# A change to a kernel

A Trainium2 kernel in Tile for eight cores. Each change is traced through the code before it is run; then its result is given, and at the end why.

## The inputs

From the reference program:

~~~python
D_MODEL = 1024
BATCH = 1
SEQ = 512
DEPTH = 2
HEAD_DIM = 64
MIX_WIDTH = D_MODEL
FOURIER_WIDTH = MIX_WIDTH // 2
N_HEADS = (MIX_WIDTH - FOURIER_WIDTH) // HEAD_DIM
N_KV_HEADS = 2
KV_GROUP = N_HEADS // N_KV_HEADS
WINDOW = 128
BLOCK = 128
ROPE_THETA = 10000.0
D_FF = 2816
CONV_WIDTH = 3
EPS = 1e-6
Q_COLS = N_HEADS * HEAD_DIM
KV_COLS = N_KV_HEADS * HEAD_DIM
IN_COLS = FOURIER_WIDTH + Q_COLS + 2 * KV_COLS
kernel_name = "hybrid_fourier_swa_convffn_encoder"
_drawn_inputs = setup_float32
def setup_float32(seed: int = 0) -> dict:
    key = jax.random.key(0)
    ks = jax.random.split(key, 16)
    f32 = jnp.float32
    res_scale = (2.0 * DEPTH) ** -0.5
    def nrm(k, shape, scale):
        return jax.random.normal(k, shape, f32) * scale
    return {
        "x": nrm(ks[0], (BATCH, SEQ, D_MODEL), 1.0),
        "norm1": 1.0 + nrm(ks[1], (DEPTH, D_MODEL), 0.02),
        "w_in": nrm(ks[2], (DEPTH, D_MODEL, IN_COLS), D_MODEL ** -0.5),
        "w_fourier": nrm(ks[3], (DEPTH, FOURIER_WIDTH, FOURIER_WIDTH), FOURIER_WIDTH ** -0.5),
        "b_fourier": nrm(ks[4], (DEPTH, FOURIER_WIDTH), 0.02),
        "q_norm": 1.0 + nrm(ks[5], (DEPTH, HEAD_DIM), 0.02),
        "k_norm": 1.0 + nrm(ks[6], (DEPTH, HEAD_DIM), 0.02),
        "sink": nrm(ks[7], (DEPTH, N_HEADS), 0.5),
        "g_fourier_out": 1.0 + nrm(ks[8], (DEPTH, FOURIER_WIDTH), 0.02),
        "g_attn_out": 1.0 + nrm(ks[9], (DEPTH, Q_COLS), 0.02),
        "w_o": nrm(ks[10], (DEPTH, MIX_WIDTH, D_MODEL), MIX_WIDTH ** -0.5 * res_scale),
        "norm2": 1.0 + nrm(ks[11], (DEPTH, D_MODEL), 0.02),
        "w_up": nrm(ks[12], (DEPTH, D_MODEL, 2 * D_FF), D_MODEL ** -0.5),
        "conv_w": nrm(ks[13], (DEPTH, CONV_WIDTH, 2 * D_FF), CONV_WIDTH ** -0.5),
        "conv_b": nrm(ks[14], (DEPTH, 2 * D_FF), 0.02),
        "w_down": nrm(ks[15], (DEPTH, D_FF, D_MODEL), D_FF ** -0.5 * res_scale),
    }
def setup_float32(seed=0):
    import zlib
    import numpy as np
    out = dict(_drawn_inputs(seed))
    spreads = {}
    factors = {'norm1': 3.169,
     'b_fourier': 3.3,
     'q_norm': 6.724,
     'k_norm': 7.362,
     'sink': 8.0,
     'g_fourier_out': 6.714,
     'g_attn_out': 5.834,
     'norm2': 5.515,
     'conv_b': 5.217}
    for name, (base, spread) in spreads.items():
        noise = np.random.default_rng([zlib.crc32(name.encode()), seed]).standard_normal(out[name].shape)
        drawn = base * np.exp(spread * noise) if base else spread * noise
        out[name] = __import__('jax').numpy.asarray(drawn.astype(out[name].dtype))
    for name, factor in factors.items():
        out[name] = (out[name] * factor).astype(out[name].dtype)
    return out
def setup_inputs():
    return {k: jnp.asarray(v).astype(jnp.bfloat16) for k, v in setup_float32(0).items()}
~~~

## The kernel

This version passes the check below.

~~~python
import numpy as np
import ml_dtypes
import concourse.bass as bass
from concourse import mybir
from concourse.libnrt import PhysicalAddress
from concourse.replica_groups import get_dma_mask_from_physical, logical_to_physical_core_id
BF = mybir.dt.bfloat16
HF = mybir.dt.float16
F32 = mybir.dt.float32
I32 = mybir.dt.int32
ACTF = mybir.ActivationFunctionType
ALU = mybir.AluOpType
ALL = ("core_a", "core_b", "hbm")
GROUPS = [list(range(8))]
NEG = -60000.0
CQ = 2.0 ** -20 / 1e-6
HS = (slice(0, 64), slice(64, 128))
def input_shard_spec():
    return {"w_down": (None, ALL, None), "x": (None, ALL, None)}
def _tok(r, f):
    return 64 * r + f
def _consts():
    bf = ml_dtypes.bfloat16
    n = 512
    own = np.array([[_tok(r, f) for f in range(64)] for r in range(8)])
    gtok = np.array([[[_tok(r, 4 * p + g) for g in range(4)] for p in range(16)] for r in range(8)]).reshape(128, 4)
    idx = np.arange(n)
    ang = 2.0 * np.pi * ((idx[:, None] * idx[None, :]) % n) / n
    C = np.cos(ang) / np.sqrt(n)
    S = np.sin(ang) / np.sqrt(n)
    dft = np.stack([C, -S], 0)[:, 0:128].reshape(2, 128, 128, 4).transpose(1, 3, 0, 2).copy()
    dft[:, 1] *= -1.0
    seq = np.zeros((8, 128, 4, 2, 64), np.float32)
    for r in range(8):
        seq[r, :, :, 0, :] = C[gtok][:, :, own[r]]
        seq[r, :, :, 1, :] = S[gtok][:, :, own[r]]
    d = 64
    inv = 1.0 / (10000.0 ** (np.arange(0, d, 2, dtype=np.float32) / d))
    a = own[:, None, :].astype(np.float32) * inv[None, :, None]
    cos = np.cos(a)
    sin = np.sin(a)
    cos64 = np.concatenate([cos, cos], 1)
    sin64 = np.concatenate([-sin, sin], 1)
    rope = np.stack([np.concatenate([cos64, cos64], 1), np.concatenate([sin64, sin64], 1)], 2)
    natural = own.reshape(-1)
    maskT = np.where(np.abs(own[:, :, None] - natural[None, None, :]) <= 128, 0.0, NEG)
    seld = np.zeros((128, 112), np.float32)
    for p in range(128):
        seld[p, 48 + p % 16] = 1.0
    return {
        "seld": seld.astype(bf),
        "dft": dft.reshape(128, -1).astype(np.float16),
        "seq": seq.reshape(8 * 128, 512).astype(np.float16),
        "rope": rope.reshape(8 * 128, 128).astype(np.float32),
        "maskT": maskT.reshape(8 * 64, 512).astype(np.float16),
    }
def kernel(tc, ins, outs):
    nc = tc.nc
    K = {k: nc.inline_tensor(v, name="cst_" + k) for k, v in _consts().items()}
    out = outs[0]
    from contextlib import ExitStack
    with ExitStack() as st:
        cp = st.enter_context(tc.sbuf_pool(name="const", bufs=1))
        wp = st.enter_context(tc.sbuf_pool(name="wts", bufs=1))
        ap = st.enter_context(tc.sbuf_pool(name="act", bufs=1))
        tp = st.enter_context(tc.sbuf_pool(name="tmp", bufs=1))
        tq = st.enter_context(tc.sbuf_pool(name="tmp2", bufs=2))
        pools = {t: st.enter_context(tc.psum_pool(name="ps" + t, bufs=n)) for t, n in (("a", 2), ("t", 4), ("b", 1), ("s", 1))}
        def ct(shape, dt, name):
            return cp.tile(shape, dt, name=name)
        dma = nc.sync.dma_start
        eye = ct([128, 128], BF, "eye")
        nc.gpsimd.memset(eye[:], 1.0)
        nc.gpsimd.affine_select(out=eye[:], in_=eye[:], compare_op=ALU.is_equal, fill=0.0, base=0,
                                pattern=[[-1, 128]], channel_multiplier=1)
        eye = eye[:]
        mats = ct([128, 4, 128], BF, "mats")
        perm, blk64, dupm, swpm = [mats[:, i, :] for i in range(4)]
        ev = eye.rearrange("p (a b c) -> p a b c", a=2, b=2)
        pv4 = perm.rearrange("p (a b c) -> p a b c", a=2, b=2)
        for b_ in range(2):
            nc.gpsimd.tensor_copy(pv4[:, :, b_], ev[:, :, 1 - b_])
        nc.gpsimd.tensor_copy(dupm.rearrange("p (a b) -> p a b", a=2), eye[:, 0:64].unsqueeze(1).to_broadcast([128, 2, 64]))
        nc.gpsimd.tensor_copy(swpm.rearrange("p (a b) -> p a b", a=2), perm[:, 0:64].unsqueeze(1).to_broadcast([128, 2, 64]))
        nc.vector.memset(blk64, 0.0)
        for o in (slice(0, 64), slice(64, 128)):
            nc.vector.memset(blk64[o, o], 1.0 / 64)
        selw = ct([128, 136], HF, "selw")
        nc.vector.memset(selw[:], 0.0)
        for i2 in range(2):
            nc.vector.memset(selw[64 * i2:64 * i2 + 64, 8 + i2:9 + i2], 1.0 / 64)
        bck = ct([128, 4, 128], HF, "bck")
        nc.vector.memset(bck[:], 0.0)
        cmat = ct([128, 5, 128], BF, "cmat")
        one1k, one512, c30, epsm, epsq = [cmat[:, i, :] for i in range(5)]
        hi = float(ml_dtypes.bfloat16(1e-6))
        for ap_, v in ((one1k, 1.0 / 1024), (epsm, 0.0), (epsm[0:1], hi), (epsm[32:33], 1e-6 - hi),
                       (one512, 1.0 / 512), (c30, 2.0 ** -30), (epsq, 0.0), (epsq[0:1], hi * 2.0 ** -20),
                       (epsq[32:33], (1e-6 - hi) * 2.0 ** -20)):
            nc.vector.memset(ap_, v)
        prowq = ct([4, 64], BF, "prowq")
        prow1 = ct([16, 128], BF, "prow1")
        nc.scalar.dma_start(out=prow1[:], in_=ins["norm1"][:, :].rearrange("l (k p) -> (l k) p", p=128))
        xr = ct([64, 1024], BF, "xr")
        dma(out=xr[:], in_=ins["x"][0])
        prow2 = ct([16, 128], BF, "prow2")
        upad = [ct([128, 514], HF, f"upad{i}") for i in range(2)]
        for u_ in upad:
            nc.vector.memset(u_[:], 0.0)
        prow = ct([128, 128], BF, "prow")
        nc.gpsimd.memset(prow[:], 0.0)
        W = [{}, {}]
        for l in range(2):
            W[l]["up"] = wp.tile([128, 8, 2, 352], BF, name=f"wup{l}")
            W[l]["dn"] = wp.tile([128, 3, 1024], BF, name=f"wdn{l}")
        def load_in(l, parts, us=(0, 4)):
            wi = ins["w_in"][l].rearrange("(k p) c -> p k c", p=128)
            res = []
            for nm in parts:
                lo, n = {"kv": (1024, 256), "u": (0, 512), "q": (512, 512)}[nm]
                if nm not in W[l]:
                    W[l][nm] = wp.tile([128, 8, n], BF, name="w" + nm)
                d = 8 if nm == "kv" else 4
                for c in (0,) if nm == "kv" else us:
                    res.append(dma(out=W[l][nm][:, c:c + d, :], in_=wi[:, c:c + d, lo:lo + n]))
            return res
        bfp = [ct([128, 512], BF, f"bfp{l}") for l in range(2)]
        for l in range(2):
            nc.gpsimd.memset(bfp[l][:], 0.0)
        def load_f(l):
            W[l]["f"] = wp.tile([128, 4, 512], BF, name="wf")
            return [dma(out=W[l]["f"][:, m:m + 2], in_=ins["w_fourier"][l].rearrange("(p m) c -> p m c", m=4)[:, m:m + 2])
                    for m in (0, 2)] + [dma(out=bfp[l][0:1, :], in_=ins["b_fourier"][l:l + 1, :])]
        def load_oa(l, hhs=(0, 1)):
            if "oa" not in W[l]:
                W[l]["oa"] = wp.tile([128, 4, 1024], BF, name="woa")
            return [dma(out=W[l]["oa"][64 * hh:64 * hh + 64],
                        in_=ins["w_o"][l, 512 + 256 * hh:768 + 256 * hh, :].rearrange("(i d) c -> d i c", d=64))
                    for hh in hhs]
        def load_of(l, es=(0, 1)):
            if "of" not in W[l]:
                W[l]["of"] = wp.tile([128, 4, 1024], BF, name="wof")
            return [dma(out=W[l]["of"][:, :, 512 * e:512 * e + 512],
                        in_=ins["w_o"][l, 0:512, 512 * e:512 * e + 512].rearrange("(k p) c -> p k c", p=128)) for e in es]
        def load_up(l, gvs=(0, 1), ks_=((0, 8),)):
            wu_ = ins["w_up"][l].rearrange("(k p) f -> p k f", p=128)
            return [dma(out=W[l]["up"][:, k0:k1, gv, :], in_=wu_[:, k0:k1, bass.ds(pid * 352 + 2816 * gv, 352)])
                    for gv in gvs for k0, k1 in ks_]
        def load_dn(l):
            wd_ = ins["w_down"][l]
            return [dma(out=W[l]["dn"][:, 0:2, :], in_=wd_[0:256, :].rearrange("(j p) c -> p j c", p=128)),
                    dma(out=W[l]["dn"][0:96, 2, :], in_=wd_[256:352, :])]
        load_in(0, ["kv"])
        load_in(0, ["q"], (0,))
        dma(out=prowq[0:2, :], in_=ins["q_norm"][:, :])
        dma(out=prowq[2:4, :], in_=ins["k_norm"][:, :])
        sinkb = ct([128, 16], BF, "sinkb")
        sk = ins["sink"].tensor if hasattr(ins["sink"], "tensor") else ins["sink"]
        dma(out=sinkb[:], in_=bass.AP(tensor=sk, offset=0, ap=[[0, 128], [1, 16]]))
        pid = nc.sync.partition_id()
        rope = ct([128, 2, 64], F32, "rope")
        dma(out=rope[:].rearrange("p a b -> p (a b)"), in_=K["rope"][bass.ds(pid * 128, 128), :])
        load_in(0, ["q"], (4,))
        seq = ct([128, 2, 576], HF, "seq")
        kkt = ct([128, 2, 2, 512], HF, "kkt")
        kk = [[kkt[:, l, hh, :] for hh in range(2)] for l in range(2)]
        qq = ct([128, 2, 4, 64], HF, "qq")
        def load_mask(l):
            return [dma(out=kkt[o, l, hh, :], in_=K["maskT"][bass.ds(pid * 64, 64), :])
                    for hh, o in ((0, slice(64, 128)), (1, slice(0, 64)))]
        load_in(0, ["u"])
        load_mask(0)
        dft = ct([128, 4, 2, 128], HF, "dft")
        crow = ct([8, 2, 352], BF, "crow")
        def load_dft():
            r = [dma(out=seq[:, 0, 0:512], in_=K["seq"][bass.ds(pid * 128, 128), :])]
            r += [dma(out=dft[:].rearrange("p a b c -> p (a b c)"), in_=K["dft"][:, :])]
            return r + load_f(0)
        seld = ct([128, 112], BF, "seld")
        eyef = ct([128, 128], F32, "eyef")
        def load_rows():
            d_ = dma
            d_(out=prow[32:40, :], in_=ins["g_fourier_out"][:, :].rearrange("l (k p) -> (l k) p", p=128))
            for hh in range(2):
                d_(out=prow[40:48, 64 * hh:64 * hh + 64],
                   in_=ins["g_attn_out"][:, 256 * hh:256 * hh + 256].rearrange("l (i d) -> l i d", d=64))
            d_(out=prow2[:], in_=ins["norm2"][:, :].rearrange("l (k p) -> (l k) p", p=128))
        def load_rest():
            r = []
            r.append(dma(out=crow[0:6], in_=ins["conv_w"][:, :, :].rearrange("l t (g c) -> (l t) g c", g=2)[:, :, bass.ds(pid * 352, 352)]))
            r.append(dma(out=crow[6:8], in_=ins["conv_b"][:, :].rearrange("l (g c) -> l g c", g=2)[:, :, bass.ds(pid * 352, 352)]))
            return r + load_oa(0) + load_of(0) + load_up(0, (0,))
        ones64 = ct([128, 64], BF, "ones64")
        nc.vector.memset(ones64[:], 1.0)
        dum = ct([128, 4], F32, "dum")
        selb_eye = ct([128, 128], HF, "eyh")
        def psum(shape, dt=F32, tag="a"):
            return pools[tag].tile(shape, dt, name="p" + tag, tag=tag)
        def warm(n, tag="t"):
            pw = psum([128, 512], F32, tag)
            for _ in range(n):
                nc.tensor.matmul(pw[:], eye, mats[:, 0:4, :], start=True, stop=True)
        def gate(d, on=None):
            tc.add_manual_dep(d.ins, (on or cc.last_trigger).ins.name,
                              mybir.DependencyInfo(mybir.DependencyClass.Sync, mybir.DependencyReason.DATA),
                              reason="bulk load after the send")
        def chain(ops):
            for a_, b_ in zip(ops, ops[1:]):
                tc.add_manual_dep(b_.ins, a_.ins.name, mybir.DependencyInfo(
                    mybir.DependencyClass.NoSync, mybir.DependencyReason.SCHED_ONLY), reason="order")
        st.enter_context(tc.manual_schedule(engines={mybir.EngineType.PE, mybir.EngineType.Activation, mybir.EngineType.Pool}))
        nc.scalar.activation(dum[:, 2:3], ones64[:, 0:1], ACTF.Abs_reciprocal_sqrt)
        xT = ap.tile([128, 8, 64], F32, name="xT0")
        xps = []
        for e in (1, 0):
            pt = psum([128, 4, 64], BF)
            for k in range(4):
                nc.tensor.transpose(pt[:, k, :], xr[:, 512 * e + 128 * k:512 * e + 128 * k + 128], eye[0:64, 0:64])
            xps.insert(0, pt)
        for e in range(2):
            nc.vector.tensor_copy(xT[:, 4 * e:4 * e + 4], xps[e][:])
        pn_ = psum([128, 16], BF, "s")
        nc.tensor.transpose(pn_[:], prow1[:], eye[0:16, 0:16])
        par1 = ct([128, 16], F32, "par1")
        nc.vector.tensor_copy(par1[:], pn_[:])
        warm(2)
        nc.gpsimd.tensor_copy(bck[0:8].rearrange("p j (h c) -> p (j h) c", h=2),
                              eye[0:8, 0:8].unsqueeze(2).to_broadcast([8, 8, 64]))
        sinkf = ct([128, 8], F32, "sinkf")
        nsink = ct([128, 8], F32, "nsink")
        par = ct([128, 128], F32, "par")
        cpar = ct([128, 6, 8], F32, "cpar")
        ctab = ct([128, 2, 2, 2, 64], F32, "ctab")
        def params_qk(mid):
            parq = ct([64, 4], BF, "parq")
            pp_ = psum([64, 4], BF, "t")
            nc.tensor.transpose(pp_[:], prowq[:], eye[0:4, 0:4])
            nc.vector.tensor_copy(parq[:], pp_[:])
            mid()
            pq_ = psum([128, 2, 4], F32, "t")
            for a_ in range(2):
                nc.tensor.matmul(pq_[:, a_, :], (dupm, swpm)[a_][0:64, :], parq[:], start=True, stop=True)
            gq = ct([128, 2, 4], F32, "gq")
            nc.vector.tensor_copy(gq[:], pq_[:])
            for l in range(2):
                for qi in (1, 0):
                    for cs in range(2):
                        nc.gpsimd.tensor_scalar(ctab[:, l, qi, cs, :], rope[:, cs, :],
                                                gq[:, cs, 2 * qi + l:2 * qi + l + 1],
                                                (0.125 if qi == 0 else 1.0) * (CQ ** 0.5 if l else 1.0), ALU.mult, ALU.mult)
        def params_sink():
            for i2 in range(2):
                hs = slice(64 * i2, 64 * i2 + 64)
                src = sinkb[hs].rearrange("p (c i) -> p i c", i=2)[:, i2]
                nc.gpsimd.tensor_copy(sinkf[hs], src)
                nc.gpsimd.tensor_scalar(nsink[hs], src, -1.0, None, ALU.mult)
        def params_rest():
            pp_ = psum([128, 128], BF, "t")
            nc.tensor.transpose(pp_[:], prow[:], eye)
            nc.vector.tensor_copy(par[:], pp_[:])
        par2 = ct([128, 16], F32, "par2")
        def params_norm2():
            pp_ = psum([128, 16], BF, "t")
            nc.tensor.transpose(pp_[:], prow2[:], eye[0:16, 0:16])
            nc.vector.tensor_copy(par2[:], pp_[:])
        def params_conv():
            pc_ = psum([128, 6, 8], BF, "t")
            for gv in range(2):
                for j in range(3):
                    sz = 128 if j < 2 else 96
                    nc.tensor.transpose(pc_[0:sz, 3 * gv + j, :], crow[:, gv, 128 * j:128 * j + sz], eye[0:8, 0:8])
            cv_, pv_ = [t_[:].rearrange("p (g j) c -> p g j c", g=2) for t_ in (cpar, pc_)]
            nc.scalar.copy(cv_[:, :, 0:2], pv_[:, :, 0:2])
            nc.scalar.copy(cv_[0:96, :, 2], pv_[0:96, :, 2])
        def newton(pss, out_dt, name):
            v = tp.tile([128, 64], F32, name="nv_" + name)
            y = tp.tile([128, 64], F32, name="ny_" + name)
            z = tp.tile([128, 64], out_dt, name="nz_" + name)
            t = tp.tile([128, 64], F32, name="nt_" + name)
            V = nc.vector
            V.tensor_scalar(y[:].bitcast(I32), pss.bitcast(I32), -0.5, 1597463007.0, ALU.mult, ALU.add)
            for it in range(2):
                V.tensor_tensor(t[:], y[:], y[:], ALU.mult)
                V.scalar_tensor_tensor(t[:], t[:], -0.5, pss, ALU.mult, ALU.mult)
                V.scalar_tensor_tensor((z if it else y)[:], t[:], 1.5, y[:], ALU.add, ALU.mult)
            return z
        def root(pss, out_dt, name):
            z = tp.tile([128, 64], out_dt, name="rz_" + name)
            nc.scalar.activation(z[:], pss, ACTF.Abs_reciprocal_sqrt)
            return z
        def norm(src, nk, ones, g, hname, rs_fn=root, nwarm=0, after=None, each=None, parts=None, pre=None, mid=None, psq=None, first=None, nsum=1):
            sq = tp.tile([128, nk, 64], BF, name="sq" + str(nk))
            xg = tp.tile([128, nk, 64], F32, name="xg" + str(nk))
            pss = psum([128, 2, 64], F32, "s")
            nc.tensor.matmul(pss[:, 0:nsum], epsm, ones64[:].unsqueeze(1).to_broadcast([128, nsum, 64]), start=True, stop=False)
            pre2 = pss[:, 1]
            pss = pss[:, 0]
            parts = parts or ([(0, 4)] if nk == 4 else [(0, 4), (4, 8)])
            for k0, k1 in parts:
                sl, hk = slice(k0, k1), k1 - k0
                nc.scalar.activation(sq[:, sl], psq[:] if psq and k0 else src[:, sl], ACTF.Square)
                xo_ = (nc.gpsimd if nk == 8 and not (psq and k0 == 0) else nc.vector).tensor_tensor(
                    xg[:, sl], src[:, sl], g[:, sl].unsqueeze(2).to_broadcast([128, hk, 64]), ALU.mult)
                if first:
                    chain([first, xo_])
                for k in range(k0, k1):
                    nc.tensor.matmul(pss, ones, sq[:, k, :], start=False, stop=(nsum == 1 and k1 == parts[-1][1] and k == k1 - 1))
            if pre:
                pre()
                pre(pre2)
            if mid:
                mid()
            if nwarm:
                warm(nwarm)
            rs = rs_fn(pss, F32, "n")
            if after:
                after()
            h = ap.tile([128, nk, 64], HF, name=hname)
            hk = nk // 2
            for e in range(2):
                sl = slice(hk * e, hk * e + hk)
                nc.vector.tensor_tensor(h[:, sl], xg[:, sl], rs[:].unsqueeze(1).to_broadcast([128, hk, 64]), ALU.mult)
                if each:
                    each(e, h[:, sl])
            return h
        def dummy(f, col):
            nc.scalar.activation(dum[:, col:col + 1], ones64[:, 0:1], f)
        uvs = [ap.tile([128, 321], BF, name=f"uvs{l}") for l in range(2)]
        uvg = [ap.tile([128, 2, 4, 328], BF, name=f"uvg{l}") for l in range(2)]
        ks = [ap.tile([128, 64], HF, name=f"ks{l}") for l in range(2)]
        hg = [ap.tile([128, 4096], BF, name=f"hg{l}") for l in range(2)]
        def hgp(l, k0, n):
            return hg[l][:, 512 * k0:512 * k0 + 512 * n].rearrange("p (r k f) -> p r k f", r=8, k=n)
        rsg = [ap.tile([128, 8, 64], F32, name=f"rsg{l}") for l in range(2)]
        dp = [ap.tile([128, 2048], BF, name=f"dp{e}") for e in range(2)]
        dg = [ap.tile([128, 2, 2048], BF, name=f"dg{l}") for l in range(2)]
        og = [dg[0][0:64].rearrange("p e c -> p (e c)"), hg[0][0:64]]
        oq = [o[:, 2048 * i:2048 * i + 2048].rearrange("p (r c) -> p r c", r=8) for o in og for i in range(2)]
        shared = [t for l in range(2) for t in (uvg[l][:], kk[l][0][0:64], kk[l][1][64:128], hg[l][:], rsg[l][:], dg[l][:])]
        cc = st.enter_context(tc.collective(replica_groups=GROUPS, shared_outs=shared, sems=25))
        semi = iter(cc.sems)
        def bcast(dst, src, prev=None, hold=False, **kw):
            s, inc, dsts = prev or (next(semi), 0, [])
            inc += cc.remote_dma_broadcast_einops(dst, src, remote_sem=s, **kw)
            dsts = dsts + [dst]
            if not hold:
                cc.wait_inc(s, inc, acquire=dsts)
            return s, inc, dsts
        def split(src):
            xs = [tp.tile([128, 8, 64], BF, name=f"uc{i}") for i in range(2)]
            nc.gpsimd.tensor_copy(xs[0][:], src[:])
            nc.gpsimd.tensor_tensor(xs[1][:], src[:], xs[0][:], ALU.subtract)
            return xs
        for l in range(2):
            w = W[l]
            nc.gpsimd.memset(uvs[l][:, 64:65], 1.0)
            if l == 0:
                h = norm(xT[:], 8, one1k, par1[:, 0:8], "h1", nwarm=2, parts=[(4, 8), (0, 4)], psq=xps[1])
            else:
                h = ap.tile([128, 8, 64], BF, name="h1b")
                sq1 = tp.tile([128, 8, 64], BF, name="sq8")
                dv = []
                for px, sl in pxs:
                    dv.append(nc.vector.tensor_tensor(h[:, sl], px[:], par1[:, 8 + sl.start:8 + sl.stop].unsqueeze(2)
                                            .to_broadcast(list(px[:].shape)), ALU.mult))
                    nc.scalar.activation(sq1[:, sl], px[:], ACTF.Square)
                rsc = tp.tile([128, 1], F32, name="rsc")
                def rms1():
                    psc = psum([128, 1], F32, "s")
                    for hs in HS:
                        nc.tensor.matmul(psc[hs], ones64[:], epsm[:, 0:1], start=True, stop=False)
                    for k in range(8):
                        for hs in HS:
                            nc.tensor.matmul(psc[hs], sq1[:, k, :], one1k[:, 0:1], start=False, stop=(k == 7))
                    nc.scalar.activation(rsc[:], psc[:], ACTF.Abs_reciprocal_sqrt)
            def tok_copy(dst, src):
                if l == 0:
                    return nc.scalar.copy(dst, src)
                return nc.scalar.activation(dst, src, ACTF.Copy, scale=rsc[:])
            sqi, qkss = {}, []
            def eps_sum(tag="s"):
                pss = psum([128, 64], F32, tag)
                nc.tensor.matmul(pss[:], (epsm, epsq)[l], ones64[:], start=True, stop=False)
                for k in range(8 * l):
                    nc.tensor.matmul(pss[:], c30, sq1[:, k, :], start=False, stop=False)
                qkss.append(pss[:])
            def rotate(psx, n, qi, sumw):
                kb = tp.tile([128, n, 64], HF, name=f"kb{n}")
                sq = tp.tile([128, n, 64], (HF, BF)[l], name=f"sqk{n}")
                nc.scalar.copy(kb[:], psx[:])
                nc.scalar.activation(sq[:], psx[:], ACTF.Square, scale=CQ ** 0.5 if l else 1.0)
                t1 = tp.tile([128, n, 64], F32, name=f"t1_{n}")
                t2 = tp.tile([128, n, 64], F32, name=f"t2_{n}")
                cb = [ctab[:, l, qi, cs, :].unsqueeze(1).to_broadcast([128, n, 64]) for cs in range(2)]
                nc.vector.tensor_tensor(t1[:], kb[:], cb[0], ALU.mult)
                def sums():
                    prot = psum([128, n, 64], F32, "t")
                    nc.tensor.matmul(prot[:].rearrange("p a b -> p (a b)"), perm, kb[:].rearrange("p a b -> p (a b)"),
                                     start=True, stop=True)
                    pss = qkss.pop(0)
                    for i in range(n):
                        nc.tensor.matmul(pss, sumw(i), sq[:, i, :], start=False, stop=(i == n - 1))
                    nc.vector.tensor_tensor(t2[:], prot[:], cb[1], ALU.mult)
                    nc.vector.tensor_tensor(t1[:], t1[:], t2[:], ALU.add)
                    return pss
                return t1, sums
            psk = psum([128, 1, 64])
            for k in range(8):
                nc.tensor.matmul(psk[:, 0, :], w["kv"][:, k, 0:128], h[:, k, :], start=(k == 0), stop=(k == 7))
            psv = psum([128, 64], F32, "bt"[l])
            if l:
                eps_sum()
            def v_proj():
                for k in range(8):
                    for hh, hs in enumerate(HS):
                        nc.tensor.matmul(psv[hs], h[:, k, :], w["kv"][:, k, 128 + 64 * hh:192 + 64 * hh],
                                         start=(k == 0), stop=(k == 7))
            if l == 0:
                for hh, o in ((0, slice(64, 128)), (1, slice(0, 64))):
                    nc.gpsimd.tensor_scalar(qq[o, hh], eye[o, o].unsqueeze(1).to_broadcast([64, 4, 64]), -NEG, None, ALU.mult)
                nc.gpsimd.tensor_copy(eyef[:], eye)
                params_qk(v_proj)
            tk, ksums = rotate(psk, 1, 1, lambda i: blk64)
            if l:
                for px, sl in pxs:
                    dv.append(nc.vector.tensor_copy(xT[:, sl], px[:]))
                chain(dv)
                xsp = split(xT)
            def k_chain():
                pssk = ksums()
                rk = root(pssk, F32, "k")
                sqi["k"] = nc.vector.tensor_tensor(ks[l][:], tk[:, 0, :], rk[:], ALU.mult)
                bk = None
                for hh in range(2):
                    hs = slice(64 * hh, 64 * hh + 64)
                    bk = bcast(kk[l][hh][hs, :].rearrange("p (r f) -> p r f", r=8), ks[l][hs, :], prev=bk, hold=(hh == 0),
                               repeat="R p f -> S p R f")
            def q_proj(mid=None):
                psq = psum([128, 4, 64])
                for i in range(4):
                    if i == 2 and mid:
                        mid()
                    for hh in range(2):
                        c0 = 256 * hh + 64 * i
                        for k in range(8):
                            nc.tensor.matmul(psq[64 * hh:64 * hh + 64, i, :], w["q"][:, k, c0:c0 + 64],
                                             h[:, k, :], start=(k == 0), stop=(k == 7))
                return rotate(psq, 4, 0, lambda i: selw[:, 8 - 2 * i:136 - 2 * i])
            def q_sums(qsums, dummy_=True):
                pssq = qsums()
                rq = root(pssq, HF, "q")
                if dummy_:
                    dummy(ACTF.Exp, 3)
                return rq
            def q_out(tq_, rq):
                pbk = psum([128, 4, 64], F32, "t")
                for i in range(4):
                    nc.tensor.matmul(pbk[:, i, :], bck[:, i, :], rq[:], start=True, stop=True)
                for hh in range(2):
                    hs = slice(64 * hh, 64 * hh + 64)
                    nc.vector.tensor_tensor(qq[hs, hh], tq_[hs], pbk[hs], ALU.mult)
            ui = []
            def u_proj(mid=None):
                psu = psum([128, 2, 128], F32, "b")
                for k in range(8):
                    if k == 4 and mid:
                        mid()
                    for e, hs in enumerate(HS):
                        wu = w["ub"][:, k, 256 * e:256 * e + 256] if l else \
                            w["u"][:, k, :].rearrange("p (a b c) -> p b a c", a=2, b=2)[:, e]
                        nc.tensor.matmul(psu[hs], h[:, k, :], wu, start=(k == 0), stop=(k == 7))
                if l:
                    tok_copy(uvs[l][:, 65:321], psu[:].rearrange("p a b -> p (a b)"))
                    dummy(ACTF.Exp, 3)
                else:
                    uc = tp.tile([128, 2, 128], F32, name="uc0")
                    nc.scalar.copy(uc[:], psu[:])
                    nc.gpsimd.tensor_tensor(uvs[l][:, 65:193], uc[:, 0], uc[:, 1], ALU.add)
                    ui.append(nc.gpsimd.tensor_tensor(uvs[l][:, 193:321], uc[:, 0], uc[:, 1], ALU.subtract))
                for e, hs in enumerate(HS):
                    bcast(uvg[l][:, e, :, 0:321], uvs[l][hs], repeat="R (p g) c -> S (R p) g c", sizes={"g": 4})
            if l == 0:
                eps_sum()
                k_chain()
                params_sink()
                nc.gpsimd.tensor_copy(selb_eye[:], eye)
                tok_copy(uvs[l][:, 0:64], psv[:])
                for d in load_dft():
                    gate(d, sqi["k"])
                load_rows()
                warm(2)
                tq_, qsums = q_proj()
                warm(1)
                eps_sum()
                rq = q_sums(qsums)
                warm(1)
                q_out(tq_, rq)
                u_proj()
            else:
                v_proj()
                k_chain()
                for d in load_of(1, (0,)):
                    gate(d, sqi["k"])
                tq_, qsums = q_proj()
                def q_mid():
                    eps_sum("t")
                    rqs.append(q_sums(qsums, dummy_=False))
                    rms1()
                    tok_copy(uvs[l][:, 0:64], psv[:])
                rqs = []
                u_proj(q_mid)
                q_out(tq_, rqs[0])
            def dft_seq(e):
                if e == 0:
                    psz.extend(psum([128, 2, 128], F32, t_) for t_ in "bs")
                for c, uses in list(enumerate((((0, 0), (2, 0)), ((1, 2), (3, 0)), ((0, 0), (2, 2)), ((1, 1), (3, 1)))))[2 * e:2 * e + 2]:
                    for g in range(4):
                        tabs = (seq[:, 0, 128 * g:128 * g + 128], seq[:, :, 128 * g + 64:128 * g + 128],
                                seq[:, 1, 64 + 128 * g:192 + 128 * g])
                        for m, t_ in uses:
                            nc.tensor.matmul(psz[m // 2][:, m % 2, :], uvg[l][:, e, g, 65 + 128 * (c - 2 * e):193 + 128 * (c - 2 * e)], tabs[t_],
                                             start=(c == 0 and g == 0 and m % 2 == 0), stop=(c == 3 and g == 3 and m % 2 == 1))
                if e:
                    for i in range(2):
                        z_ = (nc.vector.tensor_copy if i == 0 else nc.scalar.copy)(zt[:, 2 * i:2 * i + 2], psz[i][:])
            psz = []
            zt = tp.tile([128, 4, 128], HF, name="zt")
            def dft_feat():
                psf = psum([128, 4, 64], F32, "b")
                for m in range(4):
                    for cs in range(2):
                        nc.tensor.matmul(psf[:, m, :], dft[:, m, cs, :], zt[:, m, 64 * cs:64 * cs + 64],
                                         start=(cs == 0), stop=(cs == 1))
                fb = tp.tile([128, 4, 64], HF, name="fb")
                nc.vector.tensor_copy(fb[:], psf[:])
                return fb
            mx = tp.tile([128, 4], F32, name="mx")
            mf = tp.tile([128, 4], F32, name="mf")
            es = tp.tile([128, 4], F32, name="es")
            ps_ = tp.tile([128, 4], F32, name="psum_")
            den = tp.tile([128, 4], F32, name="den")
            pS, P, PT, nm = [], [], [], []
            def scores(ix):
                hh, p = ix // 2, ix % 2
                pS.append(psum([128, 512], F32, "aatt"[ix]))
                nc.tensor.matmul(pS[ix][:], qq[:, hh, 2 * p:2 * p + 2, :], kk[l][hh], start=True, stop=True)
                cs_ = slice(ix, ix + 1)
                nm.append([nc.vector.tensor_reduce(mx[:, cs_], pS[ix][:], mybir.AxisListType.X, ALU.max),
                           nc.vector.scalar_tensor_tensor(mf[:, cs_], mx[:, cs_], -1.0, nsink[:, 4 * l + ix:4 * l + ix + 1],
                                                          ALU.mult, ALU.min)])
            def expo(ix):
                P.append(tp.tile([128, 512], BF, name=f"P{ix}"))
                nc.scalar.activation(P[ix][:], pS[ix][:], ACTF.Exp, bias=mf[:, ix:ix + 1], accum_out=ps_[:, ix:ix + 1])
            def turn(ix):
                pt_ = psum([128, 4, 128], BF, "t")
                for g in range(4):
                    nc.tensor.transpose(pt_[:, g, :], P[ix][:].rearrange("p (q g) -> p g q", g=4)[:, g], eye)
                PT.append(tp.tile([128, 4, 128], BF, name=f"PT{ix}"))
                (nc.scalar.copy if ix == 3 - l else nc.vector.tensor_copy)(PT[ix][:], pt_[:])
            for ix in range(4):
                scores(ix)
            if l == 1:
                for d in load_of(1, (1,)) + load_up(1, (0,), ((4, 8),)) + load_up(1, (1,)) + load_dn(1):
                    gate(d)
            if l == 0:
                for d in load_rest():
                    gate(d, ui[0])
                nc.scalar.activation(seq[:, 1, 64:576], seq[:, 0, 0:512], ACTF.Copy, scale=-1.0)
            chain([nm[0][0], nm[0][1], nm[1][0], nm[1][1], nm[2][0], nm[2][1], nm[3][0], nm[3][1]])
            if l == 0:
                warm(5)
            else:
                dft_seq(0)
            for ix in range(4):
                expo(ix)
            nc.vector.tensor_tensor(es[:], sinkf[:, 4 * l:4 * l + 4], mf[:], ALU.add)
            def sink():
                nc.vector.tensor_tensor(den[:], ps_[:], es[:], ALU.add)
                nc.vector.reciprocal(den[:], den[:])
            if l == 0:
                nc.scalar.activation(es[:], es[:], ACTF.Exp)
                sink()
            turn(0)
            if l == 0:
                dft_seq(0)
                turn(1)
            dft_seq(1)
            for ix in range(2 - l, 4):
                turn(ix)
            if l:
                nc.scalar.activation(es[:], es[:], ACTF.Exp)
            dummy(ACTF.Abs_reciprocal_sqrt, 2)
            fb = dft_feat()
            if l:
                sink()
            if l == 0:
                params_rest()
                params_norm2()
            psf_ = {}
            for k0 in (0, 4):
                psf_[k0] = psum([128, 4, 64], F32, "t")
            def residual(k0):
                k1, pso = k0 + 4, psf_[k0]
                if l == 0:
                    for k in range(k0, k1):
                        nc.tensor.matmul(pso[:, k - k0, :], xr[:, 128 * k:128 * k + 128], eye[0:64, 0:64],
                                         start=(k == k0), stop=False)
                else:
                    for i, xp in enumerate(xsp):
                        nc.tensor.matmul(pso[:], eye, xp[:, k0:k1], start=(i == 0), stop=False)
            pY = psum([128, 2, 2, 65], F32, "a")
            for hh in range(2):
                for p in range(2):
                    for g in range(4):
                        nc.tensor.matmul(pY[:, p, hh, :], PT[2 * hh + p][:, g, :],
                                         uvg[l][:, hh, g, 0:65],
                                         start=(g == 0 and hh == 0 and p == 0),
                                         stop=(g == 3 and hh == 1 and p == 1))
            residual(0)
            psy = psum([128, 4, 64], F32, "b")
            for m in range(4):
                nc.tensor.matmul(psy[:, m, :], bfp[l][:, 128 * m:128 * m + 128], ones64[:], start=True, stop=False)
                for c in range(4):
                    nc.tensor.matmul(psy[:, m, :], w["f"][:, c, 128 * m:128 * m + 128], fb[:, c, :],
                                     start=False, stop=(c == 3))
            yq = tp.tile([128, 2, 2, 64], HF, name="yq")
            nc.vector.tensor_tensor(yq[:], pY[:, :, :, 0:64], den[:].rearrange("q (hh p) -> q p hh", p=2).unsqueeze(3).to_broadcast([128, 2, 2, 64]), ALU.mult)
            yas = []
            for c in range(2):
                ya = psum([128, 4, 64], HF, "t")
                for p in range(2):
                    nc.tensor.transpose(ya[:, 2 * p:2 * p + 2, :].rearrange("p a b -> p (a b)"),
                                        yq[:, p].rearrange("q h d -> q (h d)"), selb_eye[:])
                yas.append(ya)
            residual(4)
            yan = ap.tile([128, 4, 64], HF, name="yan")
            yo = nc.vector.tensor_tensor(yan[:], yas[1][:], par[:, 40 + 4 * l:44 + 4 * l].unsqueeze(2).to_broadcast([128, 4, 64]),
                                    ALU.mult)
            sqa = tp.tile([128, 4, 64], BF, name="sqa")
            sa = []
            def attn_sq(pss=None):
                if pss is None:
                    nc.scalar.activation(sqa[:], yas[0][:], ACTF.Square)
                    return
                sa.append(pss)
                for k in range(4):
                    nc.tensor.matmul(pss, one512, sqa[:, k, :], start=False, stop=(k == 3))
            yfn = norm(psy[:], 4, one512, par[:, 32 + 4 * l:36 + 4 * l], "yfn", pre=attn_sq, first=yo, nsum=2)
            ra = root(sa[0], F32, "a")
            x2 = ap.tile([128, 8, 64], F32, name="x2")
            ta = tp.tile([128, 8, 64], F32, name="ta")
            psa = []
            for e in range(2):
                pso = psum([128, 4, 64], F32, "a")
                for m in range(4):
                    for c in range(4):
                        m0 = 512 * e + 128 * m
                        nc.tensor.matmul(pso[:, m, :], w["oa"][:, c, m0:m0 + 128], yan[:, c, :],
                                         start=(c == 0), stop=(c == 3))
                psa.append(pso)
            for e in range(2):
                sl = slice(4 * e, 4 * e + 4)
                nc.vector.tensor_tensor(ta[:, sl], psa[e][:], ra[:].unsqueeze(1).to_broadcast([128, 4, 64]), ALU.mult)
            sq2 = tp.tile([128, 8, 64], BF, name="sq8")
            hx = ap.tile([128, 8, 64], BF, name="hx")
            pss2 = psum([128, 64], F32, "s")
            g2 = par2[:, 8 * l:8 * l + 8]
            dv = []
            for e in range(2):
                sl = slice(4 * e, 4 * e + 4)
                pso = psf_[4 * e]
                for m in range(4):
                    for c in range(4):
                        m0 = 512 * e + 128 * m
                        nc.tensor.matmul(pso[:, m, :], w["of"][:, c, m0:m0 + 128], yfn[:, c, :],
                                         start=False, stop=(c == 3 and m == 3))
                dv.append(nc.vector.tensor_tensor(x2[:, sl], ta[:, sl], pso[:], ALU.add))
                for k0, n in (((0, 2), (2, 2)), ((4, 4),))[e]:
                    sk_ = slice(k0, k0 + n)
                    dv.append(nc.vector.tensor_tensor(hx[:, sk_], x2[:, sk_], g2[:, sk_].unsqueeze(2).to_broadcast([128, n, 64]),
                                                      ALU.mult))
                    bcast(hgp(l, k0, n), hx[:, sk_], repeat="R p k f -> S p R k f")
                if l == 0 and e == 0:
                    gate(load_up(0, (1,), ((0, 4),))[0], dv[-1])
                nc.scalar.activation(sq2[:, sl], x2[:, sl], ACTF.Square)
            chain(dv)
            nc.tensor.matmul(pss2[:], epsm, ones64[:], start=True, stop=False)
            for k in range(8):
                nc.tensor.matmul(pss2[:], one1k, sq2[:, k, :], start=False, stop=(k == 7))
            rs2 = tp.tile([128, 64], F32, name="rs2")
            rso = nc.scalar.activation(rs2[:], pss2[:], ACTF.Abs_reciprocal_sqrt)
            if l == 0:
                gate(load_up(0, (1,), ((4, 8),))[0], rso)
            bcast(rsg[l][:], rs2[:], repeat="R p f -> S p R f")
            if l == 0:
                x2s = split(x2)
            dummy(ACTF.Silu, 0)
            if l == 0:
                params_conv()
            if l == 0:
                for d in load_dn(0) + [dma(out=seld[:], in_=K["seld"][:, :])] + load_in(1, ["kv", "q", "u"]) + load_mask(1) + load_f(1) + load_up(1, (0,), ((0, 4),)):
                    gate(d)
            tiles = [(0, 0), (1, 0), (2, 0), (0, 1), (1, 1), (2, 1)]
            pu = {}
            def up(ti, k0, n):
                j, gv = tiles[ti]
                sz = 128 if j < 2 else 96
                if k0 == 0:
                    pu[ti] = psum([128, 512], F32, "t")
                for k in range(k0, k0 + n):
                    c0, w_ = (0, 2) if k < 2 else (2, 2) if k < 4 else (4, 4)
                    nc.tensor.matmul(pu[ti][0:sz, :], w["up"][:, k, gv, 128 * j:128 * j + sz], hgp(l, c0, w_)[:, :, k - c0],
                                     start=(k == 0), stop=(k == 7))
            acts, cvs = [], {}
            dvo, fin = {}, []
            def conv(ti):
                j, gv = tiles[ti]
                sz = 128 if j < 2 else 96
                cp_ = cpar[0:sz, 3 * gv + j, :]
                ctap = [cp_[:, 3 * l + t:3 * l + t + 1] for t in range(3)]
                u = upad[ti % 2][0:sz]
                t = (tq.tile([128, 512], HF, name="cv1") if gv else tp.tile([128, 512], HF, name=("PT2", "PT3", "cv0")[j]))[0:sz]
                ta_, tb_ = [tp.tile([128, 512], HF, name=n_ + str(ti % 2))[0:sz] for n_ in ("P", "PT")]
                V = nc.vector
                dvo["u", ti] = V.tensor_tensor(u[:, 1:513], pu[ti][0:sz], rsg[l][0:sz].rearrange("p r f -> p (r f)"), ALU.mult)
                nc.scalar.activation(t, u[:, 1:513], ACTF.Identity, bias=cp_[:, 6 + l:7 + l], scale=ctap[1])
                if ti in (0, 1, 3):
                    nc.scalar.activation(ta_, u[:, 0:512], ACTF.Copy, scale=ctap[0])
                else:
                    dvo["a", ti] = V.tensor_scalar(ta_, u[:, 0:512], ctap[0], None, ALU.mult)
                dvo["b", ti] = V.tensor_scalar(tb_, u[:, 2:514], ctap[2], None, ALU.mult)
                if ti < 5:
                    nc.gpsimd.tensor_tensor(ta_, ta_, tb_, ALU.add)
                def finish():
                    if ti == 5:
                        at = tp.tile([128, 512], BF, name=f"at{j}")
                        hv = [slice(0, 256), slice(256, 512)]
                        for i in range(2):
                            dvo["sS"[i], ti] = V.tensor_tensor(ta_[:, hv[i]], ta_[:, hv[i]], tb_[:, hv[i]], ALU.add)
                        for i in range(2):
                            dvo["tT"[i], ti] = V.tensor_tensor(t[:, hv[i]], t[:, hv[i]], ta_[:, hv[i]], ALU.add)
                        for i in range(2):
                            av = [at[0:sz].rearrange("p (t r a) -> p r t a", t=4, r=8)[:, 4 * i:4 * i + 4]] + \
                                [a_.rearrange("p (r t a) -> p r t a", t=4, r=8)[:, 4 * i:4 * i + 4] for a_ in (cvs[j], t)]
                            dvo["mM"[i], ti] = V.tensor_tensor(*av, ALU.mult)
                        acts.append(at)
                        return
                    dvo["t", ti] = V.tensor_tensor(t, t, ta_, ALU.add)
                    if gv == 0:
                        cvs[j] = t
                        return
                    at = tp.tile([128, 512], BF, name=f"at{j}")
                    av = [at[0:sz], cvs[j], t]
                    av = [av[0].rearrange("p (t r a) -> p r t a", t=4, r=8)] + \
                        [a_.rearrange("p (r t a) -> p r t a", t=4, r=8) for a_ in av[1:]]
                    sqi['am'] = dvo["m", ti] = V.tensor_tensor(*av, ALU.mult)
                    acts.append(at)
                fin.append(finish)
                for _ in range((0, 0, 1, 1, 2, 2)[ti]):
                    fin.pop(0)()
                if 2 <= ti < 5:
                    nc.scalar.activation(cvs[ti - 2], cvs[ti - 2], ACTF.Silu)
            for k0 in (0, 2):
                for ti in range(3):
                    up(ti, k0, 2)
            for ti in range(6):
                if ti >= 3:
                    up(ti, 0, 4)
                up(ti, 4, 4)
                conv(ti)
            chain([dvo[n_[0], int(n_[1])] for n_ in "u0 b0 u1 b1 u2 t0 b2 a2 u3 t1 b3 t2 u4 b4 a4 t3 m3 u5 t4 b5 m4 a5 s5 S5 t5 T5 m5 M5".split()])
            dummy(ACTF.Abs_reciprocal_sqrt, 2)
            pds = {}
            def down(m, js):
                if js[0] == 0:
                    pds[m] = psum([128, 2, 256], F32, "aabstttt"[m])
                for j in js:
                    sz = 128 if j < 2 else 96
                    for i in range(2):
                        t0, d0 = 128 * (2 * (m % 2) + i), 256 * (m // 2)
                        nc.tensor.matmul(pds[m][:, i], acts[j][0:sz, t0:t0 + 128], w["dn"][0:sz, j, d0:d0 + 256],
                                         start=(j == 0 and i == 0), stop=(j == 2 and i == 1))
            if l == 0:
                W[1]["ub"] = wp.tile([128, 8, 512], HF, name="wub")
                def butterfly(eng, e, i, after=None):
                    o_ = eng.tensor_tensor(W[1]["ub"][:, :, 256 * e + 128 * i:256 * e + 128 * i + 128],
                                           W[1]["u"][:, :, 128 * e:128 * e + 128],
                                           W[1]["u"][:, :, 256 + 128 * e:384 + 128 * e], (ALU.add, ALU.subtract)[i])
                    if after:
                        gate(o_, after)
                butterfly(nc.gpsimd, 0, 0)
            def evac(m):
                dst = dp[m // 4][:, 512 * (m % 4):512 * (m % 4) + 512]
                return (nc.vector.tensor_copy if m % 2 and m < 7 else nc.scalar.copy)(dst, pds[m][:].rearrange("p a b -> p (a b)"))
            for j in range(2):
                for m in range(7 - j):
                    down(m, (j,))
            held = None
            for m in range(8):
                down(m, (2,) if m < 6 else (1, 2) if m < 7 else (0, 1, 2))
                last = evac(m)
                if m % 2 or m == 0:
                    e = m // 4
                    cs_ = slice(512 * (m % 4) - 512 * (m > 1), 512 * (m % 4) + 512)
                    held = bcast(dg[l][:, e, cs_], dp[e][:, cs_], prev=held if m == 1 or (l == 0 and m == 3) else None,
                                 hold=(m == 0 or (l == 0 and m == 1)), rearrange="R (S a) c -> S (R a) c", sizes={"a": 16})
            if l == 0:
                for d in load_oa(1):
                    gate(d)
                butterfly(nc.vector, 0, 1, last)
                butterfly(nc.vector, 1, 0, last)
                butterfly(nc.gpsimd, 1, 1, last)
            if l:
                x2t = w["ub"][:].rearrange("p k c -> p (k c)").bitcast(F32)[:, 0:512].rearrange("p (e c) -> p e c", e=2)
                for e in range(2):
                    pt_ = psum([128, 256], F32, "a")
                    for i, hs in enumerate(HS):
                        for k in range(2):
                            nc.tensor.transpose(pt_[hs, 128 * k:128 * k + 128], x2[:, 4 * e + 2 * i + k, :], eyef[:])
                    nc.scalar.copy(x2t[:, e], pt_[:])
            if l == 0:
                xT = ap.tile([128, 8, 64], F32, name="xT1")
                pxs = []
                for k0, k1 in ((0, 4), (4, 6), (6, 8)):
                    px = psum([128, k1 - k0, 64], F32, "t" if k0 else "b")
                    for i, xp in enumerate(x2s):
                        nc.tensor.matmul(px[:], eye, xp[:, k0:k1], start=(i == 0), stop=False)
                    pxs.append((px, slice(k0, k1)))
                warm(2)
                for px, sl in pxs:
                    k0, k1 = sl.start, sl.stop
                    e, n = k0 // 4, k1 - k0
                    for t in range(4):
                        for k in range(n):
                            c0 = 1024 * ((k0 + k) % 4 // 2) + 256 * t + 128 * (k % 2)
                            nc.tensor.matmul(px[:, k, :], dg[l][:, e, c0:c0 + 128], seld[:, 48 - 16 * t:112 - 16 * t],
                                             start=False, stop=(t == 3 and k == n - 1))
                    if k1 < 8:
                        warm(1)
                continue
            xo = ap.tile([128, 2, 256], BF, name="xo")
            for q in range(4):
                e, hs = q // 2, HS[q % 2]
                px = psum([128, 256], F32, "aabs"[q])
                for t in range(4):
                    c0 = 1024 * (q % 2) + 256 * t
                    nc.tensor.matmul(px[hs], seld[:, 48 - 16 * t:112 - 16 * t], dg[l][:, e, c0:c0 + 256],
                                     start=(t == 0), stop=(t == 3))
                nc.vector.tensor_tensor(xo[hs, e], x2t[hs, e], px[hs], ALU.add)
                if q == 1:
                    nc.sync.dma_start(out=out[0, 0:64, 0:512].rearrange("r (i c) -> i r c", i=2), in_=xo[:, 0])
            osem = [next(semi) for _ in range(4)]
            for arm in tc.SwitchCoreId([mybir.EngineType.Pool]):
                rank = arm.logical % 8
                chip = [logical_to_physical_core_id(arm.logical - rank + r_, arm.node_id_4) for r_ in range(8)]
                masks = [get_dma_mask_from_physical(c_, chip[0]) for c_ in chip]
                to = PhysicalAddress.from_phys(chip[0], node_id=arm.node_id_4)
                for i in range(4):
                    cc.remote_dma(oq[i][:, rank, :], xo[HS[i % 2], i // 2], remote_sem=osem[i], pid=to.pnc,
                                  routing_id=to.rid, dma_engine_mask=masks[rank])
                if rank == 0:
                    for i in range(4):
                        cc.wait_inc(osem[i], sum(bin(m_).count("1") for m_ in masks), acquire=[oq[i]])
            for i in range(4):
                o = 1 - i // 2
                nc.sync.dma_start(out=out[0, 64 * o:512, 256 * i:256 * i + 256].rearrange("(r f) c -> f r c", f=64), in_=oq[i][:, o:8])
~~~

## The check

Each version is built for the chip and then run in the instruction-level simulator with its race detector on. The run must end, and the outputs must be finite and agree with the reference within bounds. A version can fail by a data race, a semaphore race, a deadlock, NaN or inf, wrong values, a read of memory that it has not written, or a refusal by the build. The simulator fills memory that was never written with NaN and refuses most reads of bytes that still belong to an earlier tile. Tile gives a tile its slot at its first write; tiles of one tag take their slots in the order in which the code first writes them, while other ready work may be reordered; a deadlock over slots is found when the kernel is built.

## Change 1, to the kernel above

~~~diff
--- before.py
+++ after.py
@@ -720,7 +720,7 @@
                 ctap = [cp_[:, 3 * l + t:3 * l + t + 1] for t in range(3)]
                 u = upad[ti % 2][0:sz]
                 t = (tq.tile([128, 512], HF, name="cv1") if gv else tp.tile([128, 512], HF, name=("PT2", "PT3", "cv0")[j]))[0:sz]
-                ta_, tb_ = [tp.tile([128, 512], HF, name=n_ + str(ti % 2))[0:sz] for n_ in ("P", "PT")]
+                ta_, tb_ = [tp.tile([128, 512], HF, name=n_)[0:sz] for n_ in (f"P{ti % 4}", f"PT{ti % 2}")]
                 V = nc.vector
                 dvo["u", ti] = V.tensor_tensor(u[:, 1:513], pu[ti][0:sz], rsg[l][0:sz].rearrange("p r f -> p (r f)"), ALU.mult)
                 nc.scalar.activation(t, u[:, 1:513], ACTF.Identity, bias=cp_[:, 6 + l:7 + l], scale=ctap[1])
~~~

### Trace

1. Single hunk, in `conv`. The name of `ta_` goes from `"P" + str(ti % 2)` to `f"P{ti % 4}"`. The name of `tb_` goes from `"PT" + str(ti % 2)` to `f"PT{ti % 2}"`, which is the same string. Pool `tp` (bufs=1), SBUF, shape [128, 512] HF; tags P0 to P3 are touched. No PSUM bank, semaphore, index or access pattern changes.

2. Names by hand. ti = 0, 1, 2, 3, 4, 5 used to take P0, P1, P0, P1, P0, P1. They now take P0, P1, P2, P3, P0, P1. `tb_` keeps PT0, PT1, PT0, PT1, PT0, PT1. The loop over `(f"P{ti % 4}", f"PT{ti % 2}")` passes each full string, so no tag such as "PP0" arises.

3. Is there space for P2 and P3? `expo` already makes `tp.tile([128, 512], BF, name=f"P{ix}")` for ix 0..3. Those slots are 1024 bytes per partition, and an HF tile of 512 is also 1024. No slot grows and none is added.

4. Who owns P2 and P3 before the convolution? In the same layer they hold softmax tiles P[2] and P[3], written by `expo(2)` and `expo(3)`. Their readers are the transposes in `turn(2)` and `turn(3)`. Both turns come before `dft_feat`, the output projections and `up` on the in-order-scheduled PE queue, and nothing later indexes `P[2]` or `P[3]`. Tile makes the new first write wait on the release of the old tile, and those transposes need nothing from `conv`. A live reader is therefore not overwritten.

5. Could `t` share a slot with `ta_`? For gv = 0, `t` takes "PT2", "PT3", "cv0"; for gv = 1 it takes "cv1". None of these is P2 or P3, so the tags stay distinct.

6. Does a slot wait now form a cycle? The first writers of `ta_` are ACT for ti 0, 1, 3 and VectorE (a2, a4, a5) for the rest.
   - ti = 2: a2 formerly waited on t0, the last reader of ti 0's `ta_`. It now waits only on `turn(2)`. The chain still has `u2 t0 b2 a2`.
   - ti = 3: the ACT copy formerly waited on t1. It now waits on `turn(3)` and on u3, its input.
   - ti = 4: P0 was held by ti 0, whose last reader is t0. In the chain t0 stands well before `u4 b4 a4`.
   - ti = 5: P1 was held by ti 1, whose last reader is t1. The chain has t1 after u3 and a5 after m4.

   Each wait points to an earlier chain entry or to earlier attention work, so no cycle follows.

7. Does trace order against `finish` matter? `conv(4)` traces a4 after `conv(2)` popped finish 0, so t0 is already in the code; `conv(5)` traces a5 after `conv(3)` popped finish 1. The release of each old tile has its last accessor earlier in program order. For the `tb_` slots nothing moves: b2 waits on the GpSimd add of ti 0, whose inputs are the ACT copy and b0.

8. Do the deferred closures read the right tile? `finish` captures `ta_`, `tb_` and `t` of its own call. finish 2 (t2) reads ti 2's `ta_` in P2, run at ti = 4; finish 3 (t3) reads P3 at ti = 4, finish 4 and 5 run at ti = 5. Between ti 2's write and t2 no other tile takes P2, and the same holds for P3 and t3.

9. Partial tiles: ti 2 and 5 have sz = 96. a2 writes `ta_[0:96]`, the GpSimd add rewrites those 96, and t2 reads those 96. P1 at ti 5 is written in `[0:96]` and read in halves within that range. No unwritten partition is read.

10. Into layer 1: `expo(ix)` writes P0..P3 again. The last layer 0 readers are t4 (P0), S5's consumer T5 (P1), t2 (P2) and t3 (P3). All finish from layer 0 inputs alone, before the products that feed `down` and hence layer 1, so ACT cannot block on its own later work.

11. Operand legality: VectorE and GpSimd still read SBUF tiles starting at partition 0, so inputs share a quadrant. The Trainium skill's VectorE page ties its hang to two SBUF inputs starting in different quadrants, which does not arise here.

12. Weighing: the change loosens reuse of P0 and P1 and borrows two slots whose earlier contents are dead. The riskiest new access is the ACT write of ti 3's `ta_` into P3; it is closed by `nc.tensor.transpose(pt_[:, g, :], P[ix][:]...` in `turn(3)` being the last read, ordered by the slot release. Arithmetic is unchanged. A pass is forecast.

Verdict before the run: it passes the check (chance of passing: 96 in 100).

### Result

The version passed the check.

## Why change 1 passed

A near version deadlocked:

~~~text
concourse.bass_interp.DeadlockException: Deadlock detected!
Tile PT2_866 (needed by I-870, InstTensorScalarPtr from kernel.py::731) is waiting for a slot of tag 'PT2' (without tag= or offset=, a tile's tag is its name) of pool 'tmp' (bufs=1); all of that tag's slots are held by PT2_840.
If the tiles on a line above must be live at the same time, raise bufs= for their tag or give some of them another tag.
Core 0, ins I-869, InstTensorScalarPtr from kernel.py::730 deadlocked waiting for instruction I-870, InstTensorScalarPtr from kernel.py::731 to start in instruction I-869
[cut]
~~~

From that version to this one:

~~~diff
--- before.py
+++ after.py
@@ -721,5 +721,5 @@
                 u = upad[ti % 2][0:sz]
                 t = (tq.tile([128, 512], HF, name="cv1") if gv else tp.tile([128, 512], HF, name=("PT2", "PT3", "cv0")[j]))[0:sz]
-                ta_, tb_ = [tp.tile([128, 512], HF, name=n_ + str(ti % 4))[0:sz] for n_ in ("P", "PT")]
+                ta_, tb_ = [tp.tile([128, 512], HF, name=n_)[0:sz] for n_ in (f"P{ti % 4}", f"PT{ti % 2}")]
                 V = nc.vector
                 dvo["u", ti] = V.tensor_tensor(u[:, 1:513], pu[ti][0:sz], rsg[l][0:sz].rearrange("p r f -> p (r f)"), ALU.mult)
~~~

It holds because each new slot name is free when `conv` first writes it. `f"P{ti % 4}"` sends ti 2 and 3 to P2 and P3. These last held softmax tiles, and `turn(2)` and `turn(3)` read them for the last time before the convolution.

The dangerous family is PT. For gv 0, `t` takes `("PT2", "PT3", "cv0")[j]`, so ti 0 puts a tile in PT2 that becomes `cvs[0]`. It stays live until the product m3 multiplies it. `f"PT{ti % 2}"` keeps `tb_` on PT0 and PT1, clear of it.

The near version used `ti % 4` for both names. At ti 2 its `tb_` asked for PT2. The message says PT2_866, needed by I-870, waits for the slot held by PT2_840. Line 731 is the write of `tb_`, which takes PT2 only at ti 2; the tile of that tag that the code writes just before it is ti 0's `t`, so PT2_840 is that tile. The release needs m3, but the `chain` string puts `b2` before `m3`, so b2 waits on work placed after itself. I-869 waiting for I-870 to start fits the neighbouring `b2 a2`.

The deciding rule is in the message: without `tag=` or `offset=` a tile's tag is its name, and with bufs=1 a tag has one slot. The code supplies the order.

On a chip. No chip run of this version is shown, and a pass in the simulator leaves that open.

The trace in hindsight. Steps 4 to 6 decided it: dead owners of P2 and P3, no shared name with `t`, and slot waits that point backwards.

Step 6 is true of a2's slot wait, but as a list of all its waits it is false in "It now waits only on `turn(2)`". a2 also reads `u[:, 0:512]`, which u2 writes, and the chain puts b2 before it. Both come earlier, so the conclusion stands.

Step 10 is too broad in "before the products that feed `down`": the chain puts m3 before t4, and m3 and m4 before T5. Each of these readers precedes the product it feeds, which is enough for the step's conclusion.

Step 12 names the write into P3 as the riskiest access. The near version shows that the narrower margin was PT2 and PT3 against `t`; step 2's unchanged `tb_` names and step 5's list of `t` names together cover that. The other counts hold on recounting, and the trace left no doubt open.

To carry over. When a change renames single-buffered tiles, list every other tile with the same resulting name, including names picked from a tuple. Check that its last reader stands before the new first write in any forced instruction order.
